# A change to a kernel

A Trainium2 kernel in Tile for eight cores. Each change is traced through the code before it is run; then its result is given, and at the end why.

## The inputs

From the reference program:

~~~python
D_MODEL = 2048
BATCH = 1
SEQ = 512
DEPTH = 1
CHUNK = 64
N_MIXERS = 2
EPS = 1e-6
SSM_EXPAND = 2
D_INNER = SSM_EXPAND * D_MODEL
SSM_HEADDIM = 64
SSM_HEADS = D_INNER // SSM_HEADDIM
SSM_GROUPS = 8
SSM_HEADS_PER_GROUP = SSM_HEADS // SSM_GROUPS
SSM_STATE = 128
SSM_CONV = 4
SSD_CHUNK = CHUNK
CONV_DIM = D_INNER + 2 * SSM_GROUPS * SSM_STATE
SSM_IN = D_INNER + CONV_DIM + SSM_HEADS
DT_MIN = 1e-3
DT_MAX = 1e-1
POOL_EXPAND = 2
D_POOL = POOL_EXPAND * D_MODEL
POOL_WINDOWS = (2, 4, 8, 16)
POOL_GROUPS = len(POOL_WINDOWS)
POOL_GROUP_DIM = D_POOL // POOL_GROUPS
kernel_name = "hybrid_ssd_multiscale_pool_trunk"
_drawn_inputs = setup_float32
def setup_float32(seed: int = 0) -> dict:
    key = jax.random.key(0)
    ks = jax.random.split(key, 20)
    n_a = (DEPTH + N_MIXERS - 1) // N_MIXERS
    n_b = DEPTH // N_MIXERS
    f32 = jnp.float32
    x = jax.random.normal(ks[0], (BATCH, SEQ, D_MODEL), f32)
    ln_g = 1.0 + 0.05 * jax.random.normal(ks[1], (DEPTH, D_MODEL), f32)
    final_g = 1.0 + 0.05 * jax.random.normal(ks[2], (D_MODEL,), f32)
    ssm_w_in = jax.random.normal(ks[3], (n_a, D_MODEL, SSM_IN), f32) * D_MODEL ** -0.5
    ssm_conv_w = jax.random.normal(ks[4], (n_a, SSM_CONV, CONV_DIM), f32) * SSM_CONV ** -0.5
    ssm_conv_b = 0.01 * jax.random.normal(ks[5], (n_a, CONV_DIM), f32)
    u_dt = jax.random.uniform(ks[6], (n_a, SSM_HEADS), f32)
    dt0 = jnp.exp(u_dt * (np.log(DT_MAX) - np.log(DT_MIN)) + np.log(DT_MIN))
    ssm_dt_bias = dt0 + jnp.log(-jnp.expm1(-dt0))
    ssm_a_log = jnp.log(jax.random.uniform(ks[7], (n_a, SSM_HEADS), f32, 1.0, 16.0))
    ssm_d = 1.0 + 0.1 * jax.random.normal(ks[8], (n_a, SSM_HEADS), f32)
    ssm_norm_g = 1.0 + 0.05 * jax.random.normal(ks[9], (n_a, D_INNER), f32)
    ssm_w_out = jax.random.normal(ks[10], (n_a, D_INNER, D_MODEL), f32) * D_INNER ** -0.5
    pool_w_in = jax.random.normal(ks[11], (n_b, D_MODEL, 2 * D_POOL), f32) * D_MODEL ** -0.5
    pool_w_group = jax.random.normal(ks[12], (n_b, POOL_GROUPS, POOL_GROUP_DIM, POOL_GROUP_DIM), f32) * POOL_GROUP_DIM ** -0.5
    pool_scale = 1.0 + 0.1 * jax.random.normal(ks[13], (n_b, D_POOL), f32)
    pool_w_out = jax.random.normal(ks[14], (n_b, D_POOL, D_MODEL), f32) * D_POOL ** -0.5
    return {"x": x, "ln_g": ln_g, "final_g": final_g,
            "ssm_w_in": ssm_w_in, "ssm_conv_w": ssm_conv_w, "ssm_conv_b": ssm_conv_b,
            "ssm_dt_bias": ssm_dt_bias, "ssm_a_log": ssm_a_log, "ssm_d": ssm_d,
            "ssm_norm_g": ssm_norm_g, "ssm_w_out": ssm_w_out,
            "pool_w_in": pool_w_in, "pool_w_group": pool_w_group,
            "pool_scale": pool_scale, "pool_w_out": pool_w_out}
def setup_float32(seed=0):
    import zlib
    import numpy as np
    out = dict(_drawn_inputs(seed))
    spreads = {}
    factors = {'ssm_conv_b': 5.767}
    for name, (base, spread) in spreads.items():
        noise = np.random.default_rng([zlib.crc32(name.encode()), seed]).standard_normal(out[name].shape)
        drawn = base * np.exp(spread * noise) if base else spread * noise
        out[name] = __import__('jax').numpy.asarray(drawn.astype(out[name].dtype))
    for name, factor in factors.items():
        out[name] = (out[name] * factor).astype(out[name].dtype)
    return out
def setup_inputs():
    return {k: jnp.asarray(v).astype(jnp.bfloat16) for k, v in setup_float32(0).items()}
~~~

## The kernel

This version passes the check below.

~~~python
from concourse import bass, mybir
BF = mybir.dt.bfloat16
F32 = mybir.dt.float32
ALU = mybir.AluOpType
ACTF = mybir.ActivationFunctionType
AX = mybir.AxisListType
EPS = 1e-6
D = 2048
T = 512
DI = 4096
KT = 16
W8 = ("core_a", "core_b", "hbm")
def input_shard_spec():
    return {
        "ssm_dt_bias": (None, W8),
        "ssm_a_log": (None, W8),
        "ssm_d": (None, W8),
        "ssm_norm_g": (None, W8),
        "ssm_w_out": (None, W8, None),
    }
def kernel(tc, ins, outs):
    nc = tc.nc
    out = outs[0]
    x = ins["x"]
    w_in = ins["ssm_w_in"]
    conv_w = ins["ssm_conv_w"]
    conv_b = ins["ssm_conv_b"]
    V, S, G, PE, SY = nc.vector, nc.scalar, nc.gpsimd, nc.tensor, nc.sync
    pid = nc.sync.partition_id()
    gpid = nc.gpsimd.partition_id()
    with tc.tile_pool(name="cst", bufs=1) as cst, \
         tc.tile_pool(name="wk", bufs=2) as wk, \
         tc.tile_pool(name="ps", bufs=4, space=bass.MemoryType.PSUM) as ps:
        with tc.manual_schedule(engines={mybir.EngineType.PE, mybir.EngineType.Pool, mybir.EngineType.DVE, mybir.EngineType.Activation}):
            def sb(name, shape, dt=BF, tag=None):
                return cst.tile(shape, dt, name=name, tag=tag or name)
            def pA(name):
                return ps.tile([128, 512], F32, name=name, tag="A")
            def pB(name, shape=(128, 512), dt=F32):
                return ps.tile(list(shape), dt, name=name, tag="B")
            prow1 = sb("prow1", [16, 128])
            SY.dma_start(out=prow1[:], in_=ins["ln_g"][0].rearrange("(k f) -> k f", f=128))
            prow = sb("prow", [34, 128])
            hb = sb("hb", [128, 3, 8])
            SY.dma_start(out=prow[30:34, :], in_=ins["ssm_norm_g"][0].rearrange("(k f) -> k f", f=128))
            for i, n in enumerate(("ssm_a_log", "ssm_dt_bias", "ssm_d")):
                SY.dma_start(out=hb[:, i, :], in_=ins[n][0:1, :].partition_broadcast(128))
            xt = sb("xt", [128, 4, D], tag="t1")
            xv = x[0].rearrange("(a p) d -> p a d", p=128)
            wv = w_in[0].rearrange("(k p) n -> p k n", p=128)
            w_bc = sb("w_bc", [128, KT, 256])
            w_x = sb("w_x", [128, KT, 512], tag="t2")
            w_z = sb("w_z", [128, KT, 512])
            w_dt = sb("w_dt", [128, KT, 8])
            w_o = sb("w_o", [128, 4, D])
            for kg in range(4):
                ks = slice(4 * kg, 4 * kg + 4)
                (S if kg == 0 else SY).dma_start(out=xt[:, :, 512 * kg:512 * kg + 512],
                                                 in_=xv[:, :, 512 * kg:512 * kg + 512])
                SY.dma_start(out=w_bc[:, ks, 0:128], in_=wv[:, ks, bass.ds(pid * 128 + 8192, 128)])
                SY.dma_start(out=w_bc[:, ks, 128:256], in_=wv[:, ks, bass.ds(pid * 128 + 9216, 128)])
            SY.dma_start(out=w_dt[:], in_=wv[:, :, bass.ds(pid * 8 + 10240, 8)])
            for kg in range(4):
                ks = slice(4 * kg, 4 * kg + 4)
                SY.dma_start(out=w_x[:, ks, :], in_=wv[:, ks, bass.ds(pid * 512 + 4096, 512)])
            for kg in range(4):
                ks = slice(4 * kg, 4 * kg + 4)
                SY.dma_start(out=w_z[:, ks, :], in_=wv[:, ks, bass.ds(pid * 512, 512)])
            wov = ins["ssm_w_out"][0].rearrange("(k p) n -> p k n", p=128)
            for k in range(4):
                SY.dma_start(out=w_o[:, k, :], in_=wov[:, k, :])
            fg = sb("fg", [128, 256])
            xres = sb("xres", [128, 4, 256])
            for b in range(8):
                ps16, bs = slice(16 * b, 16 * b + 16), slice(256 * b, 256 * b + 256)
                SY.dma_start(out=fg[ps16, :], in_=ins["final_g"][bs].unsqueeze(0).partition_broadcast(16))
                SY.dma_start(out=xres[ps16, :, :],
                             in_=x[0].rearrange("(c q) d -> q c d", q=128)[bass.ds(pid * 16, 16), :, bs])
            ones = sb("ones", [128, 128])
            ident = sb("ident", [128, 128])
            U = sb("U", [128, 128])
            warm = sb("warm", [128, 512])
            V.memset(warm[:], 0.0)
            S.preload_act_table_set("natural_log_exp_and_others")
            G.memset(ones[:], 1.0)
            G.affine_select(out=ident[:], in_=ones[:], pattern=[[-1, 128]], compare_op=ALU.is_equal,
                            fill=0.0, base=0, channel_multiplier=1)
            for t in range(4):
                G.dma_start(out=prow[4 * t:4 * t + 4, :],
                            in_=conv_w[0, t, bass.ds(gpid * 512, 512)].rearrange("(k f) -> k f", f=128))
            G.dma_start(out=prow[16:20, :], in_=conv_w[0, :, bass.ds(gpid * 128 + 4096, 128)])
            G.dma_start(out=prow[20:24, :], in_=conv_w[0, :, bass.ds(gpid * 128 + 5120, 128)])
            G.dma_start(out=prow[24:28, :], in_=conv_b[0, bass.ds(gpid * 512, 512)].rearrange("(k f) -> k f", f=128))
            G.dma_start(out=prow[28:29, :], in_=conv_b[0:1, bass.ds(gpid * 128 + 4096, 128)])
            G.dma_start(out=prow[29:30, :], in_=conv_b[0:1, bass.ds(gpid * 128 + 5120, 128)])
            G.affine_select(out=U[:], in_=ones[:], pattern=[[1, 128]], compare_op=ALU.is_ge,
                            fill=0.0, base=0, channel_multiplier=-1)
            Ls = sb("Ls", [128, 128])
            G.affine_select(out=Ls[:], in_=ones[:], pattern=[[-1, 128]], compare_op=ALU.is_gt,
                            fill=0.0, base=0, channel_multiplier=1)
            epsc = sb("epsc", [128, 1], F32)
            G.memset(epsc[:], EPS)
            sel = sb("sel", [128, 2, 16])
            selz = sb("selz", [128, 3, 16])
            s16 = sb("s16", [128, 16], F32)
            comb = sb("comb", [128, 8, 16], F32)
            def consts():
                V.tensor_reduce(out=s16[:], in_=ident[:].rearrange("q (r p) -> q p r", p=16), axis=AX.X, op=ALU.add)
                V.memset(selz[:], 0.0)
                V.tensor_copy(sel[:, 0, :], s16[:])
                V.tensor_copy(sel[:, 1, :], s16[:])
                V.tensor_copy(selz[:, 1, :], s16[:])
                V.tensor_scalar(comb[:, 0, :], s16[:], 1.0 / D, None, ALU.mult)
                V.tensor_copy(comb[:, 1:8, :], comb[:, 0:1, :].to_broadcast([128, 7, 16]))
            wps = pB("wps")
            for _ in range(5):
                PE.matmul(wps[:], warm[:, 0:128], warm[:], start=True, stop=True)
            p1 = pB("p1", (128, 16), BF)
            PE.transpose(p1[:], prow1[:], ident[0:16, 0:16])
            lng = sb("lng", [128, 16], F32)
            V.tensor_copy(lng[:], p1[:])
            for _ in range(3):
                PE.matmul(wps[:], warm[:, 0:128], warm[:], start=True, stop=True)
            def taps(i):
                if i < 4:
                    return [cwh[:, 4 * t + i:4 * t + i + 1] for t in range(4)], cwh[:, 24 + i:25 + i]
                o = 16 + 4 * (i - 4)
                return [cwh[:, o + t:o + t + 1] for t in range(4)], cwh[:, 28 + i - 4:29 + i - 4]
            hT = sb("hT", [128, KT, T])
            accs = [pA("accB"), pA("accC")]
            ssq = sb("ssq", [128, 4, 4], F32)
            xsq = sb("xsq", [128, 512], BF)
            xsq2 = sb("xsq2", [128, 512], BF)
            def stats(kg):
                for a in range(4):
                    xa = xt[:, a, 512 * kg:512 * kg + 512]
                    if a % 2 == 0:
                        S.activation(xsq[:], xa, ACTF.Square, accum_out=ssq[:, a, kg:kg + 1])
                    else:
                        V.scalar_tensor_tensor(xsq2[:], xa, 1.0, xa, ALU.mult, ALU.mult,
                                               accum_out=ssq[:, a, kg:kg + 1])
            pc = sb("pc", [128, 34], F32)
            cwh = sb("cwh", [128, 30], F32)
            rhl = sb("rhl", [128, 2, 4])
            rb_ps = pB("rb_ps")
            def rstd_bcast():
                for a in range(4):
                    for i in range(2):
                        PE.matmul(rb_ps[:, 128 * a:128 * a + 128], rhl[:, i, a:a + 1].to_broadcast([128, 128]), ident[:],
                                  start=(i == 0), stop=(i == 1))
            rstd = sb("rstd", [128, 4], F32)
            for kg in range(4):
                for k in range(4 * kg, 4 * kg + 4):
                    tp = pB("tp", (128, 512), BF)
                    for a in range(4):
                        PE.transpose(tp[:, 128 * a:128 * a + 128], xt[:, a, 128 * k:128 * k + 128], ident[:])
                    if k == 14:
                        stats(kg)
                    if k % 2 == 1:
                        S.activation(hT[:, k, :], tp[:], ACTF.Copy, scale=lng[:, k:k + 1])
                    else:
                        V.tensor_scalar(hT[:, k, :], tp[:], lng[:, k:k + 1], None, ALU.mult)
                if kg == 3:
                    V.tensor_reduce(out=rstd[:], in_=ssq[:], axis=AX.X, op=ALU.add)
                    S.activation(rstd[:], rstd[:], ACTF.Ln, scale=1.0 / D, bias=epsc[:])
                    S.activation(rstd[:], rstd[:], ACTF.Exp, scale=-0.5)
                    V.tensor_copy(rhl[:, 0, :], rstd[:])
                    V.tensor_tensor(rhl[:, 1, :], rstd[:], rhl[:, 0, :], ALU.subtract)
                order = [(k, i) for k in range(4 * kg, 4 * kg + 4) for i in range(2)]
                if kg == 3:
                    order.sort(key=lambda t: t[1])
                for k, i in order:
                    if kg == 3 and (k, i) == (14, 1):
                        rstd_bcast()
                    PE.matmul(accs[i][:], w_bc[:, k, 128 * i:128 * i + 128], hT[:, k, :], start=(k == 0), stop=(k == KT - 1))
                if kg < 3:
                    stats(kg)
                if kg == 0:
                    consts()
            hbf = sb("hbf", [128, 3, 8], F32)
            aneg = sb("aneg", [128, 8], F32)
            Dc = sb("Dc", [128, 4], F32)
            pp = pB("pp", (128, 34), BF)
            PE.transpose(pp[:], prow[:], ident[0:34, 0:34])
            V.tensor_copy(pc[:], pp[:])
            V.tensor_scalar(cwh[:], pc[:, 0:30], 0.5, None, ALU.mult)
            V.tensor_copy(hbf[:], hb[:])
            S.activation(aneg[:], hbf[:, 0, :], ACTF.Exp)
            V.tensor_scalar(aneg[:], aneg[:], -1.0, None, ALU.mult)
            for h in range(2):
                V.tensor_copy(Dc[64 * h:64 * h + 64, :], hbf[64 * h:64 * h + 64, 2, h::2])
            dps = pB("dps", (128, 4, 8))
            for c in range(4):
                for k in range(KT):
                    PE.matmul(dps[:, c, :], hT[:, k, 128 * c:128 * c + 128], w_dt[:, k, :],
                              start=(k == 0), stop=(k == KT - 1))
            rstd_b = sb("rstd_b", [128, T], F32)
            rstd_h = sb("rstd_h", [128, T], F32)
            V.tensor_copy(rstd_b[:], rb_ps[:])
            xs = [sb(f"xs{i}", [128, T]) for i in range(6)]
            xsD = sb("xsD", [128, 4, T])
            class Conv:
                def __init__(self, i):
                    self.i = i
                    self.w, self.b = taps(i)
                def xr(self, acc):
                    self.x = wk.tile([128, T + 4], BF, name="xr")
                    V.memset(self.x[:, 0:3], 0.0)
                    V.tensor_tensor(self.x[:, 3:3 + T], acc[:], rstd_b[:], ALU.mult)
                    self.t0 = wk.tile([128, T], F32, name="t0")
                    S.activation(self.t0[:], self.x[:, 0:T], ACTF.Identity, bias=self.b, scale=self.w[0])
                def s(self, t):
                    V.scalar_tensor_tensor(self.t0[:], self.x[:, t:t + T], self.w[t], self.t0[:], ALU.mult, ALU.add)
                def th(self):
                    self.h = wk.tile([128, T], F32, name="th")
                    S.activation(self.h[:], self.t0[:], ACTF.Tanh)
                def fin(self):
                    V.scalar_tensor_tensor(xs[self.i][:], self.h[:], 1.0, self.t0[:], ALU.add, ALU.mult)
                def skip(self):
                    S.activation(xsD[:, self.i, :], xs[self.i][:], ACTF.Copy, scale=Dc[:, self.i:self.i + 1])
            cB, cC = Conv(4), Conv(5)
            cB.xr(accs[0])
            d1 = sb("d1", [128, 4, 8], F32)
            d2 = sb("d2", [128, 4, 8], F32)
            dtv = sb("dtv", [128, 4, 8], F32)
            abf = sb("abf", [128, 4, 8])
            V.tensor_tensor(d1[:], dps[:], rstd[:].unsqueeze(2).to_broadcast([128, 4, 8]), ALU.mult)
            cC.xr(accs[1])
            V.tensor_tensor(d1[:], d1[:], hbf[:, 1, :].unsqueeze(1).to_broadcast([128, 4, 8]), ALU.add)
            cB.s(1)
            V.scalar_tensor_tensor(d2[:], d1[:], -1.0, d1[:], ALU.mult, ALU.min)
            S.activation(d2[:], d2[:], ACTF.Exp)
            S.activation(d2[:], d2[:], ACTF.Ln, bias=1.0)
            cC.s(1)
            cB.s(2)
            V.scalar_tensor_tensor(dtv[:], d1[:], 0.0, d2[:], ALU.max, ALU.add)
            cC.s(2)
            V.tensor_tensor(abf[:], dtv[:], aneg[:].unsqueeze(1).to_broadcast([128, 4, 8]), ALU.mult)
            cB.s(3)
            cB.th()
            cC.s(3)
            cC.th()
            S.mul(rstd_h[:], rstd_b[:], 0.5)
            cB.fin()
            cC.fin()
            Bm, Cm = xs[4], xs[5]
            ewl = sb("ewl", [128, 2, 4, 8], F32)
            wts = sb("wts", [128, 6, 8], F32)
            cbm = sb("cbm", [128, 4, 128])
            Bt = sb("Bt", [128, 4, 128])
            Wl = [sb(f"Wl{c}", [128, 8, 128]) for c in range(4)]
            def decay_pre1():
                for c in range(4):
                    G.tensor_tensor(Wl[c][:], Ls[:].unsqueeze(1).to_broadcast([128, 8, 128]),
                                    abf[:, c, :].unsqueeze(2).to_broadcast([128, 8, 128]), ALU.mult)
            def decay_cs():
                cps = pB("cps", (128, 2, 32))
                ab32 = abf[:].rearrange("p c r -> p (c r)")
                PE.matmul(cps[:, 0, :], Ls[:], ab32, start=True, stop=True)
                PE.matmul(cps[:, 1, :], ones[:], ab32, start=True, stop=True)
                S.activation(ewl[:].rearrange("p a c r -> p a (c r)"), cps[:], ACTF.Exp)
            def state_weights():
                V.tensor_copy(wts[:, 0, :], ewl[:, 0, 0, :])
                V.tensor_copy(wts[:, 2, :], ewl[:, 0, 1, :])
                V.tensor_copy(wts[:, 5, :], ewl[:, 0, 2, :])
                V.tensor_tensor(wts[:, 1, :], ewl[:, 0, 0, :], ewl[:, 1, 1, :], ALU.mult)
                V.tensor_tensor(wts[:, 3:5, :], wts[:, 1:3, :], ewl[:, 1, 2:3, :].to_broadcast([128, 2, 8]), ALU.mult)
            def decay_pre2():
                cbp = pB("cbp", (128, 4, 128))
                for c in range(4):
                    sl = slice(128 * c, 128 * c + 128)
                    PE.matmul(cbp[:, c, :], Bm[:, sl], Cm[:, sl], start=True, stop=True)
                btp = pB("btp", (128, 4, 128), BF)
                for c in range(4):
                    PE.transpose(btp[:, c, :], Bm[:, 128 * c:128 * c + 128], ident[:])
                S.copy(Bt[:], btp[:])
                V.tensor_tensor(cbm[:], cbp[:], U[:].unsqueeze(1).to_broadcast([128, 4, 128]), ALU.mult)
            M = [sb(f"M{c}", [128, 8, 128]) for c in range(4)]
            Ce = [None] + [sb(f"Ce{c}", [128, 8, 128]) for c in range(1, 4)]
            dk = {}
            def decayA(c):
                dec = wk.tile([128, 8, 128], BF, name="dec")
                if c > 0:
                    ec = wk.tile([128, 8, 128], BF, name="ec")
                    dk[c] = ec
                for h in range(2):
                    hs = slice(4 * h, 4 * h + 4)
                    sg = pB("sg", (128, 4, 128))
                    for q in range(4):
                        PE.matmul(sg[:, q, :], Wl[c][:, 4 * h + q, :], U[:], start=True, stop=True)
                    S.activation(dec[:, hs, :], sg[:], ACTF.Exp)
                    if c > 0:
                        cb_ = pB("csb", (128, 4, 128))
                        for q in range(4):
                            r = 4 * h + q
                            PE.matmul(cb_[:, q, :], abf[:, c, r:r + 1].to_broadcast([128, 128]), U[:], start=True, stop=True)
                        S.activation(ec[:, hs, :], cb_[:], ACTF.Exp)
                G.tensor_tensor(M[c][:], dec[:], cbm[:, c, :].unsqueeze(1).to_broadcast([128, 8, 128]), ALU.mult)
            def decayB(c):
                V.tensor_tensor(Ce[c][:], dk[c][:],
                                Cm[:, 128 * c:128 * c + 128].unsqueeze(1).to_broadcast([128, 8, 128]), ALU.mult)
            xdt = sb("xdt", [128, 4, 4, 128])
            xdw = sb("xdw", [128, 6, 4, 128])
            def xpose(i):
                xp = pB("xp", (128, 4, 2, 64), BF)
                for c in range(4):
                    PE.transpose(xp[:, c].rearrange("p h d -> p (h d)"), xs[i][:, 128 * c:128 * c + 128], ident[:])
                V.tensor_tensor(xdt[:, :, i, :].rearrange("p c (h d) -> p c h d", h=2), xp[:],
                                dtv[:, :, 2 * i:2 * i + 2].unsqueeze(3).to_broadcast([128, 4, 2, 64]), ALU.mult)
                for v, n in ((0, 1), (1, 2), (3, 3)):
                    G.tensor_tensor(xdw[:, v:v + n, i, :].rearrange("p c (h d) -> p c h d", h=2),
                                    xdt[:, 0:n, i, :].rearrange("p c (h d) -> p c h d", h=2),
                                    wts[:, v:v + n, 2 * i:2 * i + 2].unsqueeze(3).to_broadcast([128, n, 2, 64]), ALU.mult)
            def proj(w, i, name, alloc, mid=None):
                acc = alloc(name)
                for k in range(KT):
                    if k == 8 and mid:
                        mid()
                    PE.matmul(acc[:], w[:, k, 128 * i:128 * i + 128], hT[:, k, :], start=(k == 0), stop=(k == KT - 1))
                return acc
            us = [sb(f"us{c}", [128, 4, 128]) for c in range(4)]
            sq = [sb(f"sq{c}", [128, 4, 128]) for c in range(4)]
            sz = sb("sz", [128, 4, T])
            zt = {}
            def gate_zA(i, acc):
                zr = wk.tile([128, T], BF, name="zr")
                V.tensor_tensor(zr[:], acc[:], rstd_h[:], ALU.mult)
                th = wk.tile([128, T], BF, name="zth")
                S.activation(th[:], zr[:], ACTF.Tanh)
                zt[i] = zr, th
            def gate_zB(i):
                zr, th = zt[i]
                V.scalar_tensor_tensor(sz[:, i, :], th[:], 1.0, zr[:], ALU.add, ALU.mult)
            Sb = [None] + [sb(f"Sb{c}", [128, 8, 64]) for c in range(1, 4)]
            def states(mid):
                v = 0
                for c in range(1, 4):
                    up = pB("up")
                    for e in range(c):
                        PE.matmul(up[:], Bt[:, e, :], xdw[:, v].rearrange("p a b -> p (a b)"), start=(e == 0), stop=(e == c - 1))
                        v += 1
                    S.copy(Sb[c][:].rearrange("p r d -> p (r d)"), up[:])
                    if c == 1:
                        mid()
            def ychunk(c):
                yp = pA("yp")
                for i in range(4):
                    for h in range(2):
                        r = 2 * i + h
                        o = yp[64 * h:64 * h + 64, 128 * i:128 * i + 128]
                        PE.matmul(o, xdt[:, c, i, 64 * h:64 * h + 64], M[c][:, r, :], start=True, stop=(c == 0))
                        if c > 0:
                            PE.matmul(o, Sb[c][:, r, :], Ce[c][:, r, :], start=False, stop=True)
                yD = wk.tile([128, 4, 128], BF, name="yD")
                sl = slice(128 * c, 128 * c + 128)
                V.tensor_tensor(yD[:], yp[:].rearrange("p (i l) -> p i l", i=4), xsD[:, :, sl], ALU.add)
                yDs[c] = yD
            yDs = {}
            def gate_y(c):
                V.tensor_tensor(us[c][:], yDs[c][:], sz[:, :, 128 * c:128 * c + 128], ALU.mult)
                S.activation(sq[c][:], us[c][:], ACTF.Square)
            cx = [Conv(i) for i in range(4)]
            a0 = proj(w_x, 0, "accx", pA)
            decay_pre1()
            a1 = proj(w_x, 1, "accx", pA, decay_cs)
            cx[0].xr(a0)
            cx[0].s(1)
            state_weights()
            cx[0].s(2)
            decay_pre2()
            decayA(0)
            cx[0].s(3)
            cx[0].th()
            cx[0].fin()
            cx[1].xr(a1)
            a2 = proj(w_x, 2, "accx", pA)
            cx[0].skip()
            decayA(1)
            cx[1].s(1)
            cx[1].s(2)
            cx[1].s(3)
            cx[1].th()
            cx[2].xr(a2)
            cx[1].fin()
            xpose(0)
            cx[2].s(1)
            z0 = proj(w_z, 0, "accz", pA)
            cx[1].skip()
            cx[2].s(2)
            decayB(1)
            cx[2].s(3)
            xpose(1)
            decayA(2)
            cx[2].th()
            gate_zA(0, z0)
            cx[2].fin()
            a3 = proj(w_x, 3, "accx", pA)
            cx[2].skip()
            decayB(2)
            gate_zB(0)
            xpose(2)
            decayA(3)
            z1 = proj(w_z, 1, "accz", pA)
            xs4 = sb("xs4", [128, 4], F32)
            xss = sb("xss", [128, 4], F32)
            for c in range(4):
                S.activation(xsq[:, 0:256], xres[:, c, :], ACTF.Square, accum_out=xs4[:, c:c + 1])
            cx[3].xr(a3)
            for h in range(2):
                hs = slice(1024 * h, 1024 * h + 1024)
                S.activation(w_o[:, 1, hs], w_o[:, 1, hs], ACTF.Copy, scale=pc[:, 31:32])
            cx[3].s(1)
            cx[3].s(2)
            cx[3].s(3)
            cx[3].th()
            decayB(3)
            cx[3].fin()
            V.tensor_scalar(w_o[:, 3, :], w_o[:, 3, :], pc[:, 33:34], None, ALU.mult)
            gate_zA(1, z1)
            cx[3].skip()
            V.tensor_scalar(w_o[:, 2, :], w_o[:, 2, :], pc[:, 32:33], None, ALU.mult)
            gate_zB(1)
            G.tensor_scalar(w_o[:, 0, :], w_o[:, 0, :], pc[:, 30:31], None, ALU.mult)
            z2 = proj(w_z, 2, "accz", pA)
            xpose(3)
            gate_zA(2, z2)
            gate_zB(2)
            z3 = proj(w_z, 3, "accz", pA)
            states(lambda: gate_zA(3, z3))
            gate_zB(3)
            ychunk(0)
            S.preload_act_table_set("natural_log_exp_and_others")
            ychunk(1)
            gate_y(0)
            gate_y(1)
            ychunk(2)
            gate_y(2)
            ychunk(3)
            gate_y(3)
            WD = D + 2
            recv = sb("recv", [128, 4, WD], tag="t2")
            every = sb("every", [128, 4, D], tag="t1")
            fins = [sb(f"fin{c}", [128, 256]) for c in range(4)]
            with tc.collective(replica_groups=[list(range(8))],
                               shared_outs=[recv[:], every[:]], sems=11) as cc:
                selv = sel[:].rearrange("q a b -> q (a b)")
                selh = [selz[:, 1:3, :].rearrange("q a b -> q (a b)"), selz[:, 0:2, :].rearrange("q a b -> q (a b)")]
                combv = comb[:].rearrange("q a b -> q (a b)")
                pts = {}
                fs = {}
                incs = {}
                def send(c, lo, hi, last):
                    inc = cc.remote_dma_broadcast_einops(recv[:, c, lo:hi], pts[c][:, lo:hi], remote_sem=cc.sems[c],
                                                         rearrange="R (S p) f -> S (R p) f")
                    incs[c] = incs.get(c, 0) + inc
                    if last:
                        cc.wait_inc(cc.sems[c], incs[c], acquire=[recv[:, c, :]])
                def outproj(c, n):
                    if n == 0:
                        pts[c] = wk.tile([128, WD], BF, name="pt")
                    pt = pts[c]
                    if n == 2:
                        sp = pB("sp", (128, 1))
                        for k in range(4):
                            PE.matmul(sp[:], sq[c][:, k, :], ones[:, 0:1], start=(k == 0), stop=(k == 3))
                        V.tensor_copy(pt[:, D:D + 1], sp[:])
                        V.tensor_tensor(pt[:, D + 1:D + 2], sp[:], pt[:, D:D + 1], ALU.subtract)
                    if c == 3 and n == 3:
                        for h in range(2):
                            op = pA("op")
                            cs_ = slice(1536 + 256 * h, 1792 + 256 * h)
                            for k in range(4):
                                PE.matmul(op[:, 0:256], us[c][:, k, :], w_o[:, k, cs_], start=(k == 0), stop=(k == 3))
                            (S.copy if h == 0 else V.tensor_copy)(pt[:, cs_], op[:, 0:256])
                    else:
                        op = pA("op")
                        for k in range(4):
                            PE.matmul(op[:], us[c][:, k, :], w_o[:, k, 512 * n:512 * n + 512], start=(k == 0), stop=(k == 3))
                        (S.copy if n % 2 == 0 else V.tensor_copy)(pt[:, 512 * n:512 * n + 512], op[:])
                    if n == 1:
                        send(c, 0, 1024, False)
                    if c == 3 and n == 2:
                        send(c, 1024, 1536, False)
                    if n == 3:
                        send(c, 1536 if c == 3 else 1024, WD, True)
                def fsel(c):
                    s_ = pB("s_", (128, 4))
                    f = pB("f", (128, 256))
                    for j in range(4):
                        for i in range(2):
                            PE.matmul(s_[32 * j:32 * j + 32, 0:1], selv, recv[:, c, D + i:D + i + 1],
                                      start=(i == 0), stop=(i == 1))
                    f2 = pB("f2", (128, 256)) if c == 3 else f
                    for t in ((f, f2) if c == 3 else (f,)):
                        for h in range(2):
                            for j in range(4):
                                lo = 512 * j + 256 * h
                                PE.matmul(t[32 * j:32 * j + 32, :], selh[h], recv[:, c, lo:lo + 256], start=(h == 0), stop=(h == 1))
                    sr = wk.tile([128, 1], F32, name="sr")
                    sa = wk.tile([128, 1], F32, name="sa")
                    sbx = wk.tile([128, 1], F32, name="sbx")
                    ab = wk.tile([128, 1], F32, name="ab")
                    rr = wk.tile([128, 256], F32, name="rr")
                    S.activation(sr[:], s_[:, 0:1], ACTF.Ln, scale=1.0 / DI, bias=epsc[:])
                    S.activation(sr[:], sr[:], ACTF.Exp, scale=-0.5)
                    V.scalar_tensor_tensor(xsq2[:, 0:256], f[:], 2.0, xres[:, c, :], ALU.mult, ALU.mult, accum_out=sbx[:])
                    S.activation(xsq[:, 0:256], f2[:], ACTF.Square, accum_out=sa[:])
                    V.scalar_tensor_tensor(ab[:], sa[:], sr[:], sbx[:], ALU.mult, ALU.add)
                    V.scalar_tensor_tensor(rr[:], f[:], sr[:], xres[:, c, :], ALU.mult, ALU.add)
                    fs[c] = (sr, ab, rr)
                def fcomb(c):
                    sr, ab, rr = fs[c]
                    s2 = pB("s2", (128, 1))
                    PE.matmul(s2[:], combv, ab[:], start=True, stop=True)
                    rs = wk.tile([128, 1], F32, name="rs")
                    S.activation(rs[:], s2[:], ACTF.Ln, scale=sr[:], bias=xss[:, c:c + 1])
                    S.activation(rs[:], rs[:], ACTF.Exp, scale=-0.5)
                    V.scalar_tensor_tensor(fins[c][:], rr[:], rs[:], fg[:], ALU.mult, ALU.mult)
                    if c < 3:
                        inc = cc.remote_dma_broadcast_einops(every[:, c, :], fins[c][:], remote_sem=cc.sems[4 + c],
                                                             repeat="R (b p) f -> S (R p) (b f)", sizes={"b": 8})
                        cc.wait_inc(cc.sems[4 + c], inc, acquire=[every[:, c, :]])
                    for j in range(4):
                        ev = every[:, c, 512 * j:512 * j + 512]
                        if c == 3:
                            inc = cc.remote_dma_broadcast_einops(ev, fins[c][32 * j:32 * j + 32, :], remote_sem=cc.sems[7 + j],
                                                                 repeat="R (b p) f -> S (R p) (b f)", sizes={"b": 2})
                            cc.wait_inc(cc.sems[7 + j], inc, acquire=[ev])
                        SY.dma_start(out=out[0, 128 * c:128 * c + 128, 512 * j:512 * j + 512], in_=ev)
                for n in range(4):
                    outproj(0, n)
                outproj(1, 0)
                xssp = pB("xssp", (128, 4))
                PE.matmul(xssp[:], combv, xs4[:], start=True, stop=True)
                V.tensor_scalar(xss[:], xssp[:], EPS, None, ALU.add)
                outproj(1, 1)
                for c in range(1, 4):
                    if c > 1:
                        outproj(c, 0)
                        fcomb(c - 2)
                        outproj(c, 1)
                    outproj(c, 2)
                    if c < 3:
                        fsel(c - 1)
                    outproj(c, 3)
                fsel(2)
                fcomb(2)
                fsel(3)
                fcomb(3)
~~~

## The check

Each version is built for the chip and then run in the instruction-level simulator with its race detector on. The run must end, and the outputs must be finite and agree with the reference within bounds. A version can fail by a data race, a semaphore race, a deadlock, NaN or inf, wrong values, a read of memory that it has not written, or a refusal by the build. The simulator fills memory that was never written with NaN and refuses most reads of bytes that still belong to an earlier tile. Tile gives a tile its slot at its first write; tiles of one tag take their slots in the order in which the code first writes them, while other ready work may be reordered; a deadlock over slots is found when the kernel is built. The race detector takes semaphore waits and drains, with what follows from them, as order. Queue order serves between TensorE's matmuls and transposes, except in the row-tile case below; on another engine it does not order a compute instruction's write after an earlier compute instruction's read, whatever the distance. It also counts as data races, when nothing orders them, two engines on one PSUM bank and 32-partition quadrant, reads included; two matmuls from different row tiles of one tiling mode into one bank and quadrant; and two Pool instructions in which different Q7 cores both read or both write the same 16 partitions, the cores being counted from each operand's start partition. A wait on an engine's compute instruction covers its earlier compute instructions. Most reads of SBUF or PSUM bytes last written under another tensor's name are refused, padding included.

## Change 1, to the kernel above

~~~diff
--- before.py
+++ after.py
@@ -1,4 +1,5 @@
 from concourse import bass, mybir
+from concourse.replica_groups import get_cc_xor_peer_info
 BF = mybir.dt.bfloat16
 F32 = mybir.dt.float32
 ALU = mybir.AluOpType
@@ -439,10 +440,10 @@
             gate_y(3)
             WD = D + 2
             recv = sb("recv", [128, 4, WD], tag="t2")
-            every = sb("every", [128, 4, D], tag="t1")
+            every = sb("every", [128, 4, 8, 256], tag="t1")
             fins = [sb(f"fin{c}", [128, 256]) for c in range(4)]
             with tc.collective(replica_groups=[list(range(8))],
-                               shared_outs=[recv[:], every[:]], sems=11) as cc:
+                               shared_outs=[recv[:], every[:]], sems=8) as cc:
                 selv = sel[:].rearrange("q a b -> q (a b)")
                 selh = [selz[:, 1:3, :].rearrange("q a b -> q (a b)"), selz[:, 0:2, :].rearrange("q a b -> q (a b)")]
                 combv = comb[:].rearrange("q a b -> q (a b)")
@@ -516,17 +517,20 @@
                     S.activation(rs[:], s2[:], ACTF.Ln, scale=sr[:], bias=xss[:, c:c + 1])
                     S.activation(rs[:], rs[:], ACTF.Exp, scale=-0.5)
                     V.scalar_tensor_tensor(fins[c][:], rr[:], rs[:], fg[:], ALU.mult, ALU.mult)
-                    if c < 3:
-                        inc = cc.remote_dma_broadcast_einops(every[:, c, :], fins[c][:], remote_sem=cc.sems[4 + c],
-                                                             repeat="R (b p) f -> S (R p) (b f)", sizes={"b": 8})
-                        cc.wait_inc(cc.sems[4 + c], inc, acquire=[every[:, c, :]])
-                    for j in range(4):
-                        ev = every[:, c, 512 * j:512 * j + 512]
-                        if c == 3:
-                            inc = cc.remote_dma_broadcast_einops(ev, fins[c][32 * j:32 * j + 32, :], remote_sem=cc.sems[7 + j],
-                                                                 repeat="R (b p) f -> S (R p) (b f)", sizes={"b": 2})
-                            cc.wait_inc(cc.sems[7 + j], inc, acquire=[ev])
-                        SY.dma_start(out=out[0, 128 * c:128 * c + 128, 512 * j:512 * j + 512], in_=ev)
+                    for arm in tc.SwitchCoreId([mybir.EngineType.Pool]):
+                        chip = arm.logical - arm.logical % 8
+                        node = int(arm) // 128
+                        rank = arm.logical % 8
+                        to = get_cc_xor_peer_info(arm.logical, rank, node_id_4=node)
+                        cc.remote_dma(every[:, c, rank, :], fins[c][:], remote_sem=cc.sems[4 + c], pid=to.peer_pid,
+                                      routing_id=to.peer_routing_id, dma_engine_mask=to.peer_dma_mask)
+                        if rank == 0:
+                            inc = sum(get_cc_xor_peer_info(chip + r, r, node_id_4=node).peer_dma_mask.bit_count()
+                                      for r in range(8))
+                            cc.wait_inc(cc.sems[4 + c], inc, acquire=[every[:, c]])
+                    for b in range(8):
+                        SY.dma_start(out=out[0, 128 * c:128 * c + 128, 256 * b:256 * b + 256].rearrange("(r p) f -> p r f", r=8),
+                                     in_=every[16 * b:16 * b + 16, c])
                 for n in range(4):
                     outproj(0, n)
                 outproj(1, 0)
~~~

### Trace

**Step 1. Hunks in order.**
- The import adds `get_cc_xor_peer_info`, called with a core, a rank and a node.
- `every` goes from `[128, 4, D]` to `[128, 4, 8, 256]` under tag "t1". `sems` goes from 11 to 8.
- In `fcomb`, the broadcast into `every[:, c, :]`, its `wait_inc`, and for c == 3 the four split broadcasts with four waits are removed. In their place stands `for arm in tc.SwitchCoreId([mybir.EngineType.Pool])` with one `cc.remote_dma` per arm and one `wait_inc` under `if rank == 0`.
- The output stores go from four per chunk (512 columns, 128 partitions) to eight per chunk, from `every[16 * b:16 * b + 16, c]`.

**Step 2. Size and slot of `every`.** Before: 4 * 2048 * 2 = 16384 bytes per partition. After: 4 * 8 * 256 * 2 = 16384. `xt` is `[128, 4, D]` in BF, also 16384, under the same tag "t1" in a pool with bufs=1. So `every` occupies exactly the bytes that `xt` held. There is no growth, and no space question arises.

**Step 3. Semaphore indices.** `send` uses `cc.sems[c]`, which is 0 to 3. `fcomb` now uses `cc.sems[4 + c]`, which is 4 to 7 for c = 0 to 3. Indices 8 to 10 served only the removed `cc.sems[7 + j]`. Eight semaphores cover every index, and each chunk keeps its own, so no two chunks share a count.

**Step 4. Is the new layout right?** `fsel` writes `t[32 * j:32 * j + 32, :]` with `selh[0]` filling the first 16 output rows and `selh[1]` the last 16, from columns 512j + 256h. Hence `fins[c]` holds, at partition 16b + p, row p of this core's sixteen and columns 256b to 256b + 255. For b = 0, j = h = 0; for b = 3, j = 1 and h = 1, giving column 768; for b = 7, column 1792. Sending all of it to `every[:, c, rank, :]` puts row 16r + p of chunk c at partition 16b + p, slot r.

The store takes `every[16b:16b+16, c]`, shape [16, 8, 256], into `"(r p) f -> p r f"` with r=8, also [16, 8, 256]. Row 128c + 16r + p and column 256b + f agree with the source. The partition is dim 0 on the SBUF side and no later dim steps partitions, so the DMA page's warning about that does not bite. Where `every` is filled, the layout is correct.

**Step 5. Who receives the send?** The call is `get_cc_xor_peer_info(arm.logical, rank, ...)` with `rank = arm.logical % 8`. The body of the helper is not printed; its name says the peer is the core XORed with the second argument. By hand on the first chip:
- core 0, rank 0: 0 ^ 0 = 0;
- core 1, rank 1: 1 ^ 1 = 0;
- core 3, rank 3: 3 ^ 3 = 0;
- core 7, rank 7: 7 ^ 7 = 0.

On a later chip, core 13 has rank 5, and 13 ^ 5 = 8, which is that chip's first core. So every arm addresses `chip`, the rank 0 core.

The printed wait supports this reading. Only `if rank == 0` waits, and its `inc` sums the masks of `get_cc_xor_peer_info(chip + r, r)` for r = 0 to 7, that is, of the eight senders to one receiver. Each arm holds exactly one `remote_dma`, with a single `pid=to.peer_pid`. Even without the XOR reading, eight sends in all could fill only one slot r on each of eight cores, or all eight slots on one core. The old call with `S` in its result delivered to all eight. The exchange is now a gather.

**Step 6. The receiver, rank 0.** Does core 0 read early? Its `wait_inc(cc.sems[4 + c], inc, acquire=[every[:, c]])` covers all eight r, and the SY stores that follow read bytes acquired there. The expected count is the bit count of each sender's mask, one increment per participating engine as written. Whether the builder's increments match that sum lies in unseen code. On the printed lines, core 0 has all eight slots of chunk c before the store.

**Step 7. The send's source.** `fins[c]` is written by `V.scalar_tensor_tensor(fins[c][:], rr[:], ...)` just before, and has its own tile per c. The Pool send depends on a VectorE write, which the framework orders by semaphore, and nothing rewrites `fins[c]` afterwards. This closes.

**Step 8. Cores 1 to 7.** What do their stores read? The line
`SY.dma_start(out=out[0, ...], in_=every[16 * b:16 * b + 16, c])`
stands after the switch, at the indentation of `fcomb`, so it runs on all eight cores and in none of the arms. Take core 3, c = 0, b = 0: it reads `every[0:16, 0]`, which is 16 partitions by 4096 bytes.

Which line writes those bytes on core 3? A search for writes of `every` finds only the `remote_dma`, and core 3's own send lands on core 0. No sender has core 3 as destination. `shared_outs=[recv[:], every[:]]` names the buffer; no printed line fills it. The acquire for `every[:, c]` sits in the rank 0 arm, so core 3 does not acquire anything either.

The last local writer of that slot is the loading loop, `out=xt[:, :, 512 * kg:512 * kg + 512]`, under the name `xt`. With the equal sizes from step 2, every byte read by core 3 was last written under `xt`. The same holds at b = 7 and for c = 1, 2, 3, and for each of cores 1 to 7. The check refuses most reads of bytes last written under another tensor's name.

**Step 9. Could that read be harmless?** If only core 0's `out` were compared, the values would be right, yet the refusal concerns the read itself and not the comparison. If stale bytes were allowed through, cores 1 to 7 would store rows of `x` in place of the result, which would be wrong values. Does a race come first there? No remote write ever reaches `every` on those cores, so no remote write can race with the stores.

**Step 10. Remaining places.** The removed waits go with the removed sends, and no semaphore is left waited on without an increment. On cores 1 to 7 nothing waits on `cc.sems[4 + c]`, so no hang is visible. The `remote_dma` operands are SBUF tiles of [128, 256] on both sides, in BF with equal shapes. Pool issues a DMA and touches no PSUM.

**Step 11. Weighing.** The layout, semaphore indices, sizes and the rank 0 wait hold. The finding of step 8 occurs on every schedule: at chunk 0, seven of the eight cores store from `every` bytes that still belong to `xt`. The forecast is a refused read of another tile's data. What leaves room for a pass is an unseen rule that marks shared outputs as written, together with a comparison of core 0 alone.

Verdict before the run: it reads memory that it has not written, or goes out of bounds (chance of passing: 17 in 100).

### Result

The version read memory that it had not written, or went out of bounds.

~~~text
concourse.bass_interp.WorkerFailure: Worker process crashed during simulation: 2 (exit code 1), 3 (exit code 1), 4 (exit code 1), 5 (exit code 1), 6 (exit code 1), 7 (exit code 1), 8 (exit code 1)
Worker 2 raised RuntimeError: Attempt to read data for sbuf tensor every_994 (id: 121) accessed memory that's potentially conflicting with
- xt_117 (line 37, id: 9)
(The other workers' errors are in this exception's `raised`, and on stderr.)
~~~

## Trying a fix

Step 8 found this: `every_994` (id 121) is read while its bytes belong to `xt_117` (line 37, id 9), in workers 2 to 8, likely cores 1 to 7. Every core stores, so each needs eight senders' slots and its own acquire, as before the change.

~~~diff
--- before.py
+++ after.py
@@ -522,11 +522,11 @@
                         node = int(arm) // 128
                         rank = arm.logical % 8
-                        to = get_cc_xor_peer_info(arm.logical, rank, node_id_4=node)
-                        cc.remote_dma(every[:, c, rank, :], fins[c][:], remote_sem=cc.sems[4 + c], pid=to.peer_pid,
-                                      routing_id=to.peer_routing_id, dma_engine_mask=to.peer_dma_mask)
-                        if rank == 0:
-                            inc = sum(get_cc_xor_peer_info(chip + r, r, node_id_4=node).peer_dma_mask.bit_count()
-                                      for r in range(8))
-                            cc.wait_inc(cc.sems[4 + c], inc, acquire=[every[:, c]])
+                        for r in range(8):
+                            to = get_cc_xor_peer_info(arm.logical, r, node_id_4=node)
+                            cc.remote_dma(every[:, c, rank, :], fins[c][:], remote_sem=cc.sems[4 + c], pid=to.peer_pid,
+                                          routing_id=to.peer_routing_id, dma_engine_mask=to.peer_dma_mask)
+                        inc = sum(get_cc_xor_peer_info(chip + r, r ^ rank, node_id_4=node).peer_dma_mask.bit_count()
+                                  for r in range(8))
+                        cc.wait_inc(cc.sems[4 + c], inc, acquire=[every[:, c]])
                     for b in range(8):
                         SY.dma_start(out=out[0, 128 * c:128 * c + 128, 256 * b:256 * b + 256].rearrange("(r p) f -> p r f", r=8),
~~~

With the second argument running over 0 to 7, each core sends its slot to all eight cores, itself included, and every receiver gets slots 0 to 7 before its stores. The count sums the masks of senders `chip + r` towards this rank, whose XOR is `r ^ rank`. The new risks are a helper whose argument is no plain XOR of logical numbers, a mask count that differs, or a limit on sends per arm. Bytes and semaphores stay as they were, so a pass is more likely. Chance of passing: 76 in 100.

The patched version passed the check.

The pass confirms that every core's stores now find `every` filled under its own name and that the announced counts are met; the patched version was not run on a chip. The patch cures the fault. The use of `r ^ rank` rests on a helper whose body is not printed, and the run bears it out. Given up is the gather's single send per core and chunk: each core now issues eight.

## Why change 1 failed

The check decides: most reads of bytes last written under another tensor's name are refused, and these stores' reads of `every` are among them. A wait padded at the join gives order but delivers no data. Before the change, `remote_dma_broadcast_einops` pushed into every core's `every`, and each core acquired it.

On a chip, by the code, the seven cores would store leftover `x` values while core 0 receives all slots; chip not run.

The trace in hindsight. The forecast was right. Step 8 decided it: all cores store, and only core 0's `every` is filled.

Step 8 is false in "core 3 does not acquire anything either": the join pads its count, so its stores after the switch wait for the largest announced total. Step 10 is false in "nothing waits on `cc.sems[4 + c]`" for the same reason. Step 5 is false in "could fill only one slot r on each of eight cores, or all eight slots on one core": eight sends could also fill four slots on each of two cores.

Step 5's destination was inferred from the helper's name and the rank 0 wait; the crash of workers 2 to 8 without worker 1 fits it, and so does the pass of the patched version, whose counts use the same XOR. The failing result settles step 11's doubt about `shared_outs`: naming a buffer there does not mark its bytes as written. Step 9's question, whether only core 0's `out` is compared, stays open, since the patched version fills `every` on all eight cores.

To carry over. When a broadcast to all cores becomes sends to one core inside a core switch, check on each other core who writes the buffer, under its own name, before any read left after the join; a padded wait supplies no bytes.
